# A change to a kernel

A Trainium2 kernel in raw Bass. Each change is traced through the code before it is run; then its result is given, and at the end why.

## The inputs

From the reference program:

~~~python
D_MODEL = 1024
BATCH = 1
SEQ = 128
DEPTH = 2
DEC_BATCH = 1
DEC_SEQ = 128
PAST_LEN = 128
GRID_W = 64
N_HEADS = 16
HEAD_DIM = D_MODEL // N_HEADS
D_DECAY_LORA = 64
D_AAA_LORA = 64
D_GATE_LORA = 128
GN_EPS = 64e-5
RMS_EPS = 1e-6
WIN_H = 8
WIN_W = 16
Q_COLS = 16
K_SPAN = Q_COLS + WIN_W
D_FF = 2816
N_EXPERTS = 8
TOP_K = 2
D_FF_EXPERT = 2816
ATTN_SCALE = HEAD_DIM ** -0.5
kernel_name = 'hybrid_rwkv7_natten_flow_step'
~~~

The reference program's inputs, by name, type and shape:

~~~text
x_prompt: float32 [1, 128, 1024]
x_sample: float32 [1, 128, 1024]
state_l0: float32 [1, 2, 16, 64, 64]
cache_k_l1: float32 [1, 16, 128, 64]
cache_v_l1: float32 [1, 16, 128, 64]
c: float32 [1, 1024]
c_ctx: float32 [1024]
l0_mod_w: float32 [1024, 6144]
l0_mod_b: float32 [6144]
l0_norm_mix_pre: float32 [1024]
l0_norm_mix_post: float32 [1024]
l0_norm_ffn_pre: float32 [1024]
l0_norm_ffn_post: float32 [1024]
l0_mu: float32 [6, 1024]
l0_wr: float32 [1024, 1024]
l0_wk: float32 [1024, 1024]
l0_wv: float32 [1024, 1024]
l0_wo: float32 [1024, 1024]
l0_w0: float32 [2, 1024]
l0_w1: float32 [2, 1024, 64]
l0_w2: float32 [2, 64, 1024]
l0_a0: float32 [2, 1024]
l0_a1: float32 [2, 1024, 64]
l0_a2: float32 [2, 64, 1024]
l0_g1: float32 [1024, 128]
l0_g2: float32 [128, 1024]
l0_k_k: float32 [1024]
l0_k_a: float32 [1024]
l0_r_k: float32 [16, 64]
l0_lnx_w: float32 [1024]
l0_lnx_b: float32 [1024]
l0_ffn_wg: float32 [1024, 2816]
l0_ffn_wu: float32 [1024, 2816]
l0_ffn_wd: float32 [2816, 1024]
l1_mod_w: float32 [1024, 6144]
l1_mod_b: float32 [6144]
l1_norm_mix_pre: float32 [1024]
l1_norm_mix_post: float32 [1024]
l1_norm_ffn_pre: float32 [1024]
l1_norm_ffn_post: float32 [1024]
l1_wqkv: float32 [1024, 3072]
l1_wo: float32 [1024, 1024]
l1_rpb: float32 [16, 15, 31]
l1_router_w: float32 [1024, 8]
l1_router_b: float32 [8]
l1_exp_wg: float32 [8, 1024, 2816]
l1_exp_wu: float32 [8, 1024, 2816]
l1_exp_wd: float32 [8, 2816, 1024]
~~~

## The kernel

This version passes the check below. Parts that the changes do not touch are left out, as marked.

~~~python
from contextlib import ExitStack
import concourse.bass as bass
import numpy as np
from concourse import mybir
F32 = mybir.dt.float32
F32R = mybir.dt.float32r
I32 = mybir.dt.int32
ALU = mybir.AluOpType
ACT = mybir.ActivationFunctionType
AX = mybir.AxisListType.X
P = 128
D = 1024
# ... lines 13 to 16 left out
TT = G * T
C = D // P
# ... lines 19 to 81 left out
class Order:
    def __init__(self, eng, sem):
        self.eng, self.sem, self.before, self.n, self.lead = eng, sem, 0, 0, 0
# ... lines 85 to 89 left out
        self.before, self.n, self.per = self.before + self.n, 0, per
        self.lead = self.before + i * per
    def leave(self, turns):
        if self.n != self.per:
# ... lines 94 to 102 stand in the diff
    with ExitStack() as ctx:
        def sb(name, cols, dt=F32):
            return ctx.enter_context(nc.sbuf_tensor(name, [P, cols], dt))[:, :]
        def sem(name):
            return ctx.enter_context(nc.semaphore(name))
        W = sb("W", W_COLS)
        XT = sb("XT", C * TT).rearrange("p (c t) -> p c t", c=C)
        HT = sb("HT", C * TT).rearrange("p (c t) -> p c t", c=C)
        B = [sb(f"B{i}", C * TT).rearrange("p (c t) -> p c t", c=C) for i in range(3)]
# ... lines 112 to 127 left out
        PS = [ctx.enter_context(nc.psum_tensor(f"PS{i}", [P, 512], F32))[:, :] for i in range(8)]
# ... lines 129 to 134 left out
        IDENT, ONES, HEADS = con("ident"), con("ones"), con("heads")
        SEEN = con("seen").rearrange("p (e k t) -> p e k t", e=2, k=2)
        PAIRM = con("pair").rearrange("p (e t) -> p e t", e=2)
        PAIRT = PAIRM[:, ::-1]
# ... lines 139 to 177 left out
        GB = [scratch(0, 8 * P).rearrange("p (q k t) -> p q k t", q=4, k=2) for _ in range(2)]
        GK = [scratch(0, 8 * P).rearrange("p (q k t) -> p q k t", q=4, k=2) for _ in range(2)]
        TN = [scratch(0, 4 * P).rearrange("p (q t) -> p q t", q=4) for _ in range(2)]
        TR = [scratch(0, 4 * P).rearrange("p (q t) -> p q t", q=4) for _ in range(2)]
        Z = [scratch(0, 4 * P).rearrange("p (q t) -> p q t", q=4) for _ in range(2)]
# ... lines 183 to 232 left out
        wo_sbuf = [sem(f"wo_sbuf{i}") for i in range(2)]
# ... lines 234 to 242 left out
        sq_ready, sum_ready, root_ready = sem("sq_ready"), sem("sum_ready"), sem("root_ready")
        h_ready, x_ready = sem("h_ready"), sem("x_ready")
        mixed_ready, hid_psum, hid_sbuf = sem("mixed_ready"), sem("hid_psum"), sem("hid_sbuf")
        prep_psum, prep_act, prep_pool, prep_dve = (sem("prep_psum"), sem("prep_act"), sem("prep_pool"),
                                                    sem("prep_dve"))
        chain_psum = [sem(f"chain_psum{i}") for i in range(2)]
        chain_sbuf = [sem(f"chain_sbuf{i}") for i in range(2)]
# ... lines 250 to 256 stand in the diff
                                                          sem("exp_ready"), sem("prob_ready"))
        probT_psum, probT_sbuf, att_psum, att_sbuf = (sem("probT_psum"), sem("probT_sbuf"), sem("att_psum"),
# ... lines 259 to 262 left out
        sel_ready, gather_psum = sem("sel_ready"), sem("gather_psum")
        selT_psum, selT_sbuf = sem("selT_psum"), sem("selT_sbuf")
# ... lines 265 to 270 stand in the diff
        for name, n in (("mod0", MOD_LOADS), ("ffn", FFN_LOADS), ("mod1", MOD_LOADS), ("exp", 0)):
            loads[name] = list(had)
# ... lines 273 to 281 left out
        def wo_tile(l, j, k):
            at = j * D + k * P
            if l == 0 and j >= 6:
                return B[2].rearrange("p c t -> p (c t)")[:, at - 6 * D:at - 6 * D + P]
# ... lines 286 to 289 left out
        def _(sp):
            def load(phase, m, src):
                s = (START[phase] + m) % RING
                sp.dma_start(W[:, s * LOAD:(s + 1) * LOAD], src).then_inc(slot_full[s], 16)
            def pair_block(c, p):
                src = a["w_rkv"][c] if isinstance(c, int) else \
                    a["w_rkv"][bass.ds(c, 1)].rearrange("a p n -> (a p) n")
                sp.dma_start(W[:, HALF * p:HALF * (p + 1)], src).then_inc(pair_full[p], 16)
            for m in range(MOD_LOADS):
                if m >= RING:
                    sp.wait_ge(lo_ready, 2 * (m - RING + 1))
                load("mod0", m, a["w_mod"][0, m])
            sp.wait_ge(lo_ready, 2 * MOD_LOADS)
            sp.dma_start(LORA, a["w_lora"]).then_inc(lora_full, 16)
            pair_block(0, 0)
            pair_block(1, 1)
            with sp.Fori(0, 3) as i:
                for p in range(2):
                    sp.wait_ge(prep_act, 4 * (2 * i + p) + 2)
                    pair_block(2 * i + p + 2, p)
            sp.wait_ge(prep_psum, 6 * (C - 1) + 3)
            sp.wait_ge(prep_dve, 6 * (C - 1) + 1)
            sp.dma_start(W[:, 0:6 * D], a["w_o"][0, :, 0:6 * D]).then_inc(wo_full[0], 16)
            sp.dma_start(B[2].rearrange("p c t -> p (c t)"), a["w_o"][0, :, 6 * D:8 * D]).then_inc(wo_full[1], 16)
            sp.wait_ge(state_ready, C)
            sp.wait_ge(state_out, 16 * C)
            sp.wait_ge(z_ready, C)
            for m in range(FFN_LOADS):
                if (START["ffn"] + m) % RING == 0 and m < RING:
                    sp.wait_ge(wo_psum[0], 4)
                if m >= RING:
                    sp.wait_ge(lo_ready, UNITS["ffn"] + 2 * (m - RING + 1))
                load("ffn", m, a["w_ffn"][m])
            for m in range(MOD_LOADS):
                sp.wait_ge(lo_ready, UNITS["mod1"] + 2 * (m - RING + 1))
                load("mod1", m, a["w_mod"][1, m])
            sp.wait_ge(lo_ready, UNITS["exp"])
            def attention_block(c, p, cols, full):
                src = a["w_qkv"][c][:, cols] if isinstance(c, int) else \
                    a["w_qkv"][bass.ds(c, 1), :, cols].rearrange("a p n -> (a p) n")
                sp.dma_start(W[:, HALF * p + cols.start:HALF * p + cols.stop], src).then_inc(full[p], 16)
# ... lines 331 to 334 left out
            sp.dma_start(W[:, WO1:W_COLS], a["w_o"][1]).then_inc(wo_full[1], 16)
            with sp.Fori(0, 3) as i:
                for p in range(2):
                    sp.wait_ge(qkv_psum, 2 * (2 * i + p) + 2)
                    attention_block(2 * i + p + 2, p, weights, apair_full)
                    sp.wait_ge(att_psum, 2 * i + p + 1)
                    attention_block(2 * i + p + 2, p, context, actx_full)
            sp.wait_ge(att_sbuf, C)
            sp.wait_ge(kv_out[0], 32 * C // 2)
            sp.wait_ge(kv_out[1], 32 * C // 2)
            def job(j, e, following, first=1):
                for m in range(first, FFN_LOADS + 1):
                    sp.wait_ge(lo_ready, 2 * FFN_LOADS * j + UNITS["exp"] + 2 * (m - RING + 1))
                    e, n = (e, m) if m < FFN_LOADS else (following, 0)
                    src = a["w_exp"][e, n] if isinstance(e, int) else \
                        a["w_exp"][bass.ds(e, 1), n].rearrange("a p n -> (a p) n")
                    load("exp", m, src)
            for m in range(RING):
                if (START["exp"] + m) % RING == WO1 // LOAD:
                    sp.wait_ge(wo_psum[1], 4)
                load("exp", m, a["w_exp"][0, m])
            job(0, 0, 1, RING)
            with sp.Fori(1, NE - 1) as j:
                job(j, j, j + 1)
            sp.wait_ge(jobs_ready, 1)
            def listed(j):
                return sp.value_load(JOBI[0:1, j], min_val=0, max_val=NE - 1)
            job(NE - 1, NE - 1, listed(slice(NE, NE + 1)))
# ... lines 363 to 371 stand in the diff
            def unit(phase, u, j, by_hi, by_lo):
                at = 2 * FFN_LOADS * j + UNITS[phase] + u
# ... lines 374 to 377 left out
            def modulation(l):
# ... lines 379 to 389 left out
                for t in range(MOD_TILES):
# ... lines 391 to 397 left out
                            return last
                        unit(phase, 4 * t + n, 0, lambda w: part(w, n == 0, False), lambda w: part(w, False, n == 3))
# ... lines 400 to 411 stand in the diff
                for b in range(4):
                    if b >= 2:
                        pe.wait_ge(wo_sbuf[l], b - 1)
                    for half in range(2):
                        for kc in range(C):
# ... lines 417 to 422 stand in the diff
                        blk[:, BLK:BLK + 384].rearrange("p (n m) -> p n m", n=3))
            def chain(e, c, k, ins):
                ins.then_inc(chain_psum[e], 1)
            def prep_rkv(c, r, p):
# ... lines 427 to 430 left out
                for n in range(2):
                    for kc in range(C):
                        last = mm(PS[4][:, TT * n:TT * n + TT], w[:, n, kc], B[n][:, kc],
                                  start=(kc == 0), stop=(kc == C - 1))
                last.then_inc(prep_psum, 1)
                for kc in range(C):
                    mm(PS[5][:, 0:TT], w[:, 2, kc], B[2][:, kc], start=(kc == 0), stop=(kc == C - 1))
# ... lines 438 to 447 left out
            def prep_norm(c):
                pe.wait_ge(prep_pool, 3 * c + 1)
                if not (isinstance(c, int) and c == 0):
                    pe.wait_ge(prep_dve, 6 * (c - 1) + 6)
                mm(PS[6][:, 0:TT], HEADS, SQ, start=True, stop=True).then_inc(prep_psum, 1)
            def prep_coef(c):
                pe.wait_ge(prep_pool, 3 * c + 3)
                pe.wait_ge(prep_dve, 6 * c + 2)
                mm(PS[6][:, 0:TT], HEADS, COEF, start=True, stop=True)
                for g in range(G):
                    last = nc.tensor.transpose(PS[6][:, TT + P * g:TT + P * g + P], RKV[:, 2, P * g:P * g + P],
                                               IDENT)
                last.then_inc(prep_psum, 1)
            def prep_hat(c):
                pe.wait_ge(prep_dve, 6 * c + 5)
                for n in range(4):
                    last = nc.tensor.transpose(PS[6][:, P * n:P * n + P], HATT[:, n], IDENT)
                last.then_inc(prep_psum, 1)
            def heads(q):
                hl, g = q // 2, q % 2
                return slice(N * hl, N * hl + N), slice(T * g, T * g + T)
            def gram(e, c, p, k):
                if k > 1 or not (isinstance(c, int) and c == 0):
                    pe.wait_ge(chain_sbuf[e], CH * c + k - 1)
                if k == 1:
                    pe.wait_ge(prep_pool, 3 * c + 3)
                for q in range(4):
                    rows, cs = heads(q)
                    bank = PS[2 * e + q // 2]
                    if k < 3:
                        lhs = (BT if k == 1 else KT)[p][rows, e, cs]
                        rhs = AR[p][e][rows, :, cs]
                        out = bank[:, 256 * (q % 2):256 * (q % 2) + 256].rearrange("p (k t) -> p k t", k=2)
                    else:
                        lhs, rhs = AR[p][e][rows, 0, cs], BT[p][rows, e, cs]
                        out = bank[:, P * (q % 2):P * (q % 2) + P]
# ... lines 484 to 500 stand in the diff
                pe.wait_ge(prep_dve, 6 * c + 5)
                for q in range(4):
# ... lines 503 to 508 left out
            def solve0(e, c):
                pe.wait_ge(chain_sbuf[e], CH * c + 14)
                for q in range(4):
                    last = mm(PS[2 * e][:, N * q:N * q + N], TR[e][:, q], RHS[e][:, q], start=True, stop=True)
# ... lines 513 to 515 left out
            def solve1(e, c):
                first, _ = halves(e)
                pe.wait_ge(chain_sbuf[e], CH * c + 15)
                for q in range(4):
                    last = mm(PS[2 * e + 1][:, N * q:N * q + N], GB[e][first, q, 0], U[e][first, q],
                              start=True, stop=True)
                last.then_inc(chain_psum[e], 1)
            def solve2(e, c):
                _, then = halves(e)
                pe.wait_ge(chain_sbuf[e], CH * c + 16)
# ... lines 526 to 529 left out
            def outputs(c, p):
                for e in range(2):
                    pe.wait_ge(chain_sbuf[e], CH * c + 17)
                pe.wait_ge(prep_dve, 6 * c + 6)
# ... lines 534 to 596 left out
            norm_sum(1)
            pe.wait_ge(lora_full, 16)
            w1 = LORA.rearrange("p (n k m) -> p n k m", n=3, k=C)
            for n in range(3):
                pe.wait_ge(mixed_ready, n + 1)
                for kc in range(C):
                    last = mm(PS[2 + n][:, 0:TT], w1[:, n, kc], B[n][:, kc], start=(kc == 0), stop=(kc == C - 1))
# ... lines 604 to 615 left out
            mix_step(7, 1, None, True)
            gn_mean(7)
# ... lines 618 to 624 stand in the diff
                    def run(w):
                        for g in range(groups):
                            for k in range(2):
                                for i, x in enumerate(parts):
# ... lines 629 to 635 left out
            def turn_hidden(base, s, groups):
                pe.wait_ge(hm_ready, base + s + 1)
                for g in range(groups):
                    for f in range(2):
                        at = T * (groups * f + g)
                        last = nc.tensor.transpose(PS[2 * (s % 2)][:, at:at + T], HM[:, g, P * f:P * f + P], IDENT)
# ... lines 642 to 674 left out
            for c in range(C):
                for g in range(G):
# ... lines 677 to 683 stand in the diff
                w = W[:, HALF * p:HALF * p + BLK].rearrange("p (n k m) -> p n k m", n=3, k=C)
                pe.wait_ge(apair_full[p], 16 * (r + 1))
# ... lines 686 to 697 left out
            def scores(c, p):
# ... lines 699 to 703 left out
                for hl in range(2):
                    rows = slice(N * hl, N * hl + N)
                    for g in range(G):
                        mm(PS[2 + hl][:, P * g:P * g + P], QK[p][rows, 0, T * g:T * g + T],
# ... lines 708 to 711 left out
            def attend(c, p, r):
# ... lines 713 to 718 left out
                for hl in range(2):
                    for n in range(3):
                        last = nc.tensor.transpose(PS[4 + hl][:, P * n:P * n + P], PN[:, hl, P * n:P * n + P], IDENT)
                last.then_inc(probT_psum, 1)
                if r is not None:
# ... lines 724 to 727 left out
                for hl in range(2):
                    rows = slice(N * hl, N * hl + N)
                    mm(PS[6][rows, 0:T], VA[p][:, 0, rows], PT[:, hl, 0:P], start=True, stop=True)
                    mm(PS[6][rows, T:2 * T], VA[p][:, 1, rows], PT[:, hl, P:2 * P], start=True, stop=False)
                    last = mm(PS[6][rows, T:2 * T], ctx_v[:, rows], PT[:, hl, 2 * P:3 * P], start=False, stop=True)
                last.then_inc(att_psum, 1)
            pe.wait_ge(h_ready, 3)
# ... lines 735 to 738 left out
                attend(2 * i + 1, 1, i + 1)
                attend(2 * i + 2, 0, i + 1)
# ... lines 741 to 747 stand in the diff
                for c in range(C):
                    last = nc.tensor.transpose(PS[2 * g + c // 4][:, P * (c % 4):P * (c % 4) + P],
                                               HT[:, c, T * g:T * g + T], IDENT)
# ... lines 751 to 758 left out
            ch = RT["CH"]
            mm(PS[5][:, 0:NE], SEEN[:, 0, 0], ch[:, 0], start=True, stop=True)
            mm(PS[5][:, NE:2 * NE], ONES, ch[:, 0], start=True, stop=False)
            mm(PS[5][:, NE:2 * NE], SEEN[:, 0, 0], ch[:, 1], start=False, stop=True)
            mm(PS[5][:, 2 * NE:3 * NE], ONES, ch[:, 0], start=True, stop=False)
            mm(PS[5][:, 2 * NE:3 * NE], ONES, ch[:, 1], start=False, stop=True).then_inc(place_psum, 1)
# ... lines 765 to 801 left out
        def _(act):
# ... lines 803 to 805 left out
            act.dma_start(XT, a["x"]).then_inc(x_in, 16)
# ... lines 807 to 809 left out
            def split(phase, u, j=0):
# ... lines 811 to 816 left out
                fn(HI[:, u % NBUF], raw_unit(phase, u), ACT.Copy).then_inc(hi_ready, 1)
            def condition(l):
# ... lines 819 to 821 left out
                fn(XHI[:, :, 0:G], COND, ACT.Copy).then_inc(cond_hi, 1)
            def modulation(l):
                def row(t):
# ... lines 825 to 827 left out
                    fn(ROW[t % 2][0:4], PS[t % 2][0:4], ACT.Copy).then_inc(row_sbuf, 1)
                for t in range(MOD_TILES):
                    for n in range(4):
                        split(f"mod{l}", 4 * t + n)
# ... lines 832 to 849 stand in the diff
            act.wait_ge(eps_ready, 1)
            norm(1, XT)
# ... lines 852 to 854 left out
            fn(HID[:, 1], PS[3][:, 0:TT], ACT.Copy).then_inc(hid_sbuf, 1)
            act.wait_ge(hid_psum, 3)
            fn(HID[:, 2], PS[4][:, 0:TT], ACT.Sigmoid).then_inc(hid_sbuf, 1)
            def prep_rkv(c, p):
# ... lines 859 to 862 left out
                fn(RKV[:, 0:2], PS[4].rearrange("p (n t) -> p n t", n=2), ACT.Copy)
                act.wait_ge(prep_psum, 6 * c + 2)
                if not first:
                    act.wait_ge(prep_dve, 6 * c)
                    act.wait_ge(z_ready, c - 1)
                fn(RKV[:, 2], PS[5][:, 0:TT], ACT.Copy)
                fn(GATE[p], PS[5][:, TT:2 * TT], ACT.Copy).then_inc(prep_act, 1)
            def prep_tanh(c, p):
                act.wait_ge(prep_psum, 6 * c + 3)
                act.wait_ge(prep_dve, 6 * c + 1)
# ... lines 873 to 880 left out
                fn(THA, THA, ACT.Identity, scale=-0.5, bias=BIASES[:, 3:4]).then_inc(prep_act, 1)
            def prep_root(c):
# ... lines 883 to 889 stand in the diff
                fn(PX, CUX, ACT.Exp).then_inc(prep_act, 1)
            def solve(e, c):
                def banks(k):
                    act.wait_ge(chain_psum[e], CH * c + k)
                return banks
            def right_side(e, c):
                act.wait_ge(chain_psum[e], CH * c + 14)
                for hl in range(2):
                    last = fn(RHS[e][:, 2 * hl:2 * hl + 2],
                              PS[2 * e + hl][:, 0:2 * N].rearrange("p (q i) -> p q i", q=2), ACT.Copy)
                last.then_inc(chain_sbuf[e], 1)
            def solve0(e, c):
                act.wait_ge(chain_psum[e], CH * c + 15)
                fn(U[e], PS[2 * e][:, 0:4 * N].rearrange("p (q i) -> p q i", q=4), ACT.Copy)\
                    .then_inc(chain_sbuf[e], 1)
            def solve1(e, c):
                then = slice(64, 128) if e == 0 else slice(0, 64)
                act.wait_ge(chain_psum[e], CH * c + 16)
                fn(WU[e][then], PS[2 * e + 1][then, 0:4 * N].rearrange("p (q i) -> p q i", q=4), ACT.Copy)\
                    .then_inc(chain_sbuf[e], 1)
            def outputs(c):
# ... lines 911 to 913 left out
                fn(SFIN, PS[7][:, TT:TT + 2 * N], ACT.Copy).then_inc(state_ready, 1)
                fn(YT, PS[7][:, 0:TT], ACT.Copy).then_inc(gn_sbuf, 1)
                act.wait_ge(state_ready, c + 1)
                dst = a["out_state"][c] if isinstance(c, int) else \
                    a["out_state"][bass.ds(c, 1)].rearrange("a p n -> (a p) n")
                act.dma_start(dst, SFIN).then_inc(state_out, 16)
# ... lines 920 to 922 left out
            def mix_step(c, prep, tail):
                if tail:
                    gn_root_(c - 1)
                if prep is not None:
                    prep_rkv(*prep)
                    prep_tanh(*prep)
                    prep_root(prep[0])
                    prep_exp(prep[0])
# ... lines 931 to 942 left out
                mix_step(2 * i + 2, (2 * i + 3, 1), True)
                order.leave(3)
# ... lines 945 to 952 stand in the diff
                def gate(s):
                    act.wait_ge(lo_used, 2 * FFN_LOADS * j + UNITS[phase] + gu_unit(s, 3) + 1)
# ... lines 955 to 959 left out
                def hidden(s):
# ... lines 961 to 963 left out
                    fn(HHI[:, :, 0:width], PS[2 * (s % 2)][:, 0:2 * width].rearrange("p (f t) -> p f t", f=2),
                       ACT.Copy).then_inc(hhi_ready, 1)
# ... lines 966 to 979 left out
            act.wait_ge(h_ready, 2)
            fn(XHI, HT, ACT.Copy).then_inc(xhi_ready, 1)
            swiglu("ffn", 0, 0, G)(NS - 1)
            act.wait_ge(lo_used, UNITS["mod1"])
            for g in range(G):
                for half in range(2):
# ... lines 986 to 999 stand in the diff
                if not isinstance(c, int) or c >= 2:
                    half = (c - p) * 8
                    act.wait_ge(kv_out[p], 2 * half)
                    act.wait_ge(att_psum, c - 1)
                fn(QK[p], PS[0].rearrange("p (n t) -> p n t", n=2), ACT.Copy).then_inc(qkv_sbuf, 1)
                act.wait_ge(qkv_psum, 2 * c + 2)
                fn(VA[p], PS[1][:, 0:TT].rearrange("p (g i) -> p g i", g=G), ACT.Copy).then_inc(qkv_sbuf, 1)
            def attend(c, nxt):
# ... lines 1008 to 1010 left out
                for hl in range(2):
                    for s, (lo, hi) in enumerate(((0, P), (P, 3 * P))):
                        last = fn(EX[:, hl, lo:hi], SC[:, hl, lo:hi], ACT.Exp, bias=NMX[:, hl, s:s + 1],
                                  accum_out=SUM[:, hl, s:s + 1])
                last.then_inc(exp_ready, 1)
                if nxt is not None:
# ... lines 1017 to 1020 left out
                for hl in range(2):
                    last = fn(PT[:, hl], PS[4 + hl][:, 0:3 * P], ACT.Copy)
                last.then_inc(probT_sbuf, 1)
                act.wait_ge(att_psum, c + 1)
                dst = B[1][:, c] if isinstance(c, int) else B[1][:, bass.ds(c, 1)].rearrange("p a t -> p (a t)")
                fn(dst, PS[6][:, 0:TT], ACT.Copy).then_inc(att_sbuf, 1)
            attend_in(0, 0)
            attend(0, (1, 1))
            with act.Fori(0, 3) as i:
                attend(2 * i + 1, (2 * i + 2, 0))
# ... lines 1031 to 1038 stand in the diff
                last = fn(HN[:, b // 2, 512 * (b % 2):512 * (b % 2) + 512], PS[b], ACT.Copy)
            last.then_inc(hn_sbuf, 1)
            act.wait_ge(logit_ready, 1)
            fn(RT["EXL"], RT["LG"], ACT.Exp).then_inc(logit_exp, 1)
            def gathered(j):
                act.wait_ge(gather_psum, j + 1)
                for b in range(2):
                    last = fn(XHI[:, 4 * b:4 * b + 4, 0:SLOTS], PS[1 + 2 * b].rearrange("p (c s) -> p c s", c=4),
                              ACT.Copy)
                last.then_inc(xhi_ready, 1)
            def job(j):
# ... lines 1050 to 1055 left out
                for half in range(2):
                    last = fn(YNAT[:, 0, 512 * half:512 * half + 512], PS[4 + half], ACT.Copy)
# ... lines 1058 to 1068 left out
            norm(8, ACC)
        @block.gpsimd
        def _(pool):
            order = Order(pool, pool_order)
            tt = nc.gpsimd.tensor_tensor
            def prep_keys(c, p):
# ... lines 1075 to 1077 left out
                pool.wait_ge(prep_dve, 6 * c + 1)
                kk = PP[p][:, 4:5].to_broadcast([P, TT])
# ... lines 1080 to 1086 stand in the diff
                pool.wait_ge(prep_act, 4 * c + 4)
                if not first:
                    pool.wait_ge(gn_psum, 3 * (c - 2) + 1)
                if not (isinstance(c, int) and c == 0):
                    for e in range(2):
# ... lines 1092 to 1097 stand in the diff
                    order(tt(THA[:, e], THA[:, e], KKN, ALU.mult))
                    tt(AR[p][e][:, 0], KKN, PX[:, e], ALU.mult)
# ... lines 1100 to 1103 left out
                    last = PW[:, e, end:end + 1].to_broadcast([P, T])
                    tt(HATT[:, 2 * e], BT[p][:, e, 0:T], last, ALU.mult)
                    order(tt(HATT[:, 2 * e + 1], KT[p][:, e, 0:T], last, ALU.mult))
                order(tt(COEF, kin[:, 0], kin[:, 1], ALU.add))
                order(tt(COEF, COEF, RKV[:, 0], ALU.mult))
                tt(COEF, COEF, PP[p][:, 7:8].to_broadcast([P, TT]), ALU.mult).then_inc(prep_pool, 1)
            def prep(c, p):
# ... lines 1111 to 1123 stand in the diff
                order(nc.gpsimd.memset(BIAS[p][:, :, 2 * P:3 * P], 0.0))
            def bias(c, r, p):
# ... lines 1126 to 1129 left out
                tt(BIAS[p][:, :, P:2 * P], raw, con("window").unsqueeze(1).to_broadcast([P, 2, P]), ALU.add)\
                    .then_inc(bias_ready, 1)
            def leave(c, p):
                pool.wait_ge(qkv_sbuf, 2 * c + 2)
                for name, src in (("out_k", QK[p][:, 1, 0:T]), ("out_v", VA[p][:, 0])):
                    dst = a[name][c] if isinstance(c, int) else a[name][bass.ds(c, 1)].rearrange("a p n -> (a p) n")
                    pool.dma_start(dst, src).then_inc(kv_out[p], 16)
# ... lines 1137 to 1144 left out
        def _(dve):
# ... lines 1146 to 1162 left out
            def gains(l):
                dve.wait_ge(col_in, 16)
                dve.wait_ge(mod_psum, MOD_TILES * (l + 1))
                b = col(f"mod_b{l}").unsqueeze(2).to_broadcast([P, 6 * C, G])
                order(tt(MOD[:, l], PS[2][:, 0:12 * C].rearrange("p (j g) -> p j g", g=G), b, ALU.add))
                for n, (name, at, add) in enumerate((("pre_mix", 1, 1.0), ("post_mix", 2, 0.0), ("pre_ffn", 4, 1.0),
                                                     ("post_ffn", 5, 0.0))):
                    g = col(f"{name}{l}").unsqueeze(2).to_broadcast([P, C, G])
                    last = stt(GAIN[:, l, n], MOD[:, l, C * at:C * at + C], add, g, ALU.add, ALU.mult)
                last.then_inc(mod_ready, 1)
                dve.wait_ge(mod_ready, l + 1)
            def norm_pre(n, l, k):
                dve.wait_ge(root_ready, n)
                order(nc.vector.reciprocal(RSTD, RMS))
                order(tt(B[1], XT, RSTD.unsqueeze(1).to_broadcast([P, C, TT]), ALU.mult))
                for c in range(C):
                    for g in range(G):
                        cs = slice(T * g, T * g + T)
                        last = ts(HT[:, c, cs], B[1][:, c, cs], GAIN[:, l, k, c, g:g + 1],
                                  MOD[:, l, (0 if k == 0 else 3) * C + c, g:g + 1], ALU.mult, ALU.add)
                last.then_inc(h_ready, 1)
            def norm_post(n, l, k, src, order=order):
                dve.wait_ge(root_ready, n)
                order(nc.vector.reciprocal(RSTD, RMS))
                order(tt(B[1], src, RSTD.unsqueeze(1).to_broadcast([P, C, TT]), ALU.mult))
                for c in range(C):
                    for g in range(G):
# ... lines 1190 to 1196 stand in the diff
            gains(0)
            for n, (name, at, f, b) in enumerate((("w0", 0, 0.5, 0.0), ("w0", C, 0.5, 0.0), ("a0", 0, 0.5, 0.0),
# ... lines 1199 to 1201 left out
                last = ts(PAIR[:, :, n], col(name)[:, at:at + C], f, b, ALU.mult, ALU.add)
            order(last)
            norm_pre(1, 0, 0)
            dve.wait_ge(h_ready, 1)
            hh = HT.rearrange("p c (g t) -> p (c g) t", g=G)
            xx = XX.rearrange("p (n t) -> p n t", t=T)
            tt(xx[:, :, 1:T - 1], hh[:, :, 0:T - 2], hh[:, :, 2:T], ALU.add)
# ... lines 1209 to 1212 left out
            for n, v in enumerate((1, 4, 5, 0, 2, 3)):
                if n >= 3:
                    dve.wait_ge(hid_psum, n - 2)
                for c in range(C):
                    last = stt(B[n % 3][:, c], xc[:, c], col("mu")[:, C * v + c:C * v + c + 1], HT[:, c],
                               ALU.mult, ALU.add)
                last.then_inc(mixed_ready, 1)
            dve.wait_ge(mixed_ready, 6)
            def prep_params(c, r, p):
# ... lines 1222 to 1227 left out
                nc.vector.tensor_copy(PP[p].unsqueeze(1), PAIR[:, cs]).then_inc(prep_dve, 1)
            def prep_floor(c):
                dve.wait_ge(prep_psum, 6 * c + 4)
                ts(SQ, PS[6][:, 0:TT], 1e-24, None, ALU.max).then_inc(prep_dve, 1)
            def prep_unit(c):
                dve.wait_ge(prep_act, 4 * c + 3)
                order(nc.vector.reciprocal(RROOT, ROOT))
                stt(KKN, KKR, -1.0, RROOT, ALU.mult, ALU.mult).then_inc(prep_dve, 1)
            def prep_scan(c):
                dve.wait_ge(prep_act, 4 * c + 2)
                for e in range(2):
                    for g in range(G):
                        cs = slice(T * g, T * g + T)
                        x, y = LD[:, e, cs], CUM[:, e, cs]
                        if e:
                            x, y = x[:, ::-1], y[:, ::-1]
                        last = nc.vector.tensor_tensor_scan(y, ONES, x, CENTRE, ALU.mult, ALU.add)
                last.then_inc(prep_dve, 1)
            def prep_bonus(c, p):
                dve.wait_ge(prep_psum, 6 * c + 5)
                tt(BONUS[p], PS[6][:, 0:TT], RKV[:, 2], ALU.mult)
                nc.vector.tensor_copy(VN[p], PS[6][:, TT:2 * TT].rearrange("p (g i) -> p g i", g=G))\
                    .then_inc(prep_dve, 1)
            def prep_hat(c, p):
                dve.wait_ge(prep_psum, 6 * c + 6)
                nc.vector.tensor_copy(HATN[p], PS[6].rearrange("p (n j) -> p n j", n=4)).then_inc(prep_dve, 1)
            def gram(e, c, k):
                dve.wait_ge(chain_psum[e], CH * c + k)
                if k < 3:
                    dst = (GB if k == 1 else GK)[e]
                    m = SEEN[:, e].rearrange("p k t -> p (k t)").unsqueeze(1).to_broadcast([P, 2, 2 * P])
                    for hl in range(2):
                        last = tt(dst[:, 2 * hl:2 * hl + 2].rearrange("p q k t -> p q (k t)"),
                                  PS[2 * e + hl].rearrange("p (q x) -> p q x", q=2), m, ALU.mult)
# ... lines 1262 to 1282 stand in the diff
                tt(U[e][then], U[e][then], PS[2 * e][then, 0:4 * N].rearrange("p (q i) -> p q i", q=4), ALU.add)\
                    .then_inc(chain_sbuf[e], 1)
            def gn_centre(c):
                dve.wait_ge(gn_psum, 3 * c + 2)
                order(stt(YC, PS[7][:, 0:TT], -1.0 / N, YT, ALU.mult, ALU.add))
                tt(YQ, YC, YC, ALU.mult).then_inc(gn_sbuf, 1)
            def gn_tail(c, p):
# ... lines 1290 to 1292 left out
                order(ts(YS, YS, PP[p][:, 8:9], PP[p][:, 9:10], ALU.mult, ALU.add))
                order(tt(YS, YS, BONUS[p], ALU.add))
                dst = HT[:, c] if isinstance(c, int) else HT[:, bass.ds(c, 1)].rearrange("p a t -> p (a t)")
                tt(dst, YS, GATE[p], ALU.mult).then_inc(z_ready, 1)
            def mix_step(c, p, prep, tail):
# ... lines 1298 to 1303 left out
                if prep is not None:
                    prep_params(prep[0], prep[2], prep[1])
                for e in range(2):
                    gram(e, c, 2)
                for e in range(2):
# ... lines 1309 to 1314 stand in the diff
                    for e in range(2):
# ... lines 1316 to 1322 stand in the diff
                    prep_hat(*prep[:2])
                for e in range(2):
# ... lines 1325 to 1332 stand in the diff
            with dve.Fori(0, 3) as i:
                order.enter(i, STEPS_DVE_MIX)
# ... lines 1335 to 1340 left out
            norm_post(2, 0, 1, B[0])
# ... lines 1342 to 1580 left out
~~~

## The check

Each version is built for the chip and then run in the instruction-level simulator with its race detector on. The run must end, and the outputs must be finite and agree with the reference within bounds. A version can fail by a data race, a semaphore race, a deadlock, NaN or inf, wrong values, a read of memory that it has not written, or a refusal by the build. The simulator fills memory that was never written with NaN and refuses most reads of bytes that still belong to an earlier tile.

## Change 1, to the kernel above

~~~diff
--- before.py
+++ after.py
@@ -94,9 +94,9 @@
             raise ValueError(f"the loop has {self.n} steps, not {self.per}")
         self.before += turns * self.per
         self.n, self.lead = 0, self.before
-STEPS_DVE_MIX = 16
+STEPS_DVE_MIX = 12
 STEPS_ACT_MIX = 6
-STEPS_POOL_MIX = 22
+STEPS_POOL_MIX = 26
 STEPS_DVE_ATT = 4
 STEPS_DVE_JOB = 1
 def build(nc, a):
@@ -250,7 +250,7 @@
         gn_psum, gn_sbuf, gn_root, z_ready = sem("gn_psum"), sem("gn_sbuf"), sem("gn_root"), sem("z_ready")
         state_ready, state_out = sem("state_ready"), sem("state_out")
         gu_psum, sg_ready, yn_psum, yt_psum = sem("gu_psum"), sem("sg_ready"), sem("yn_psum"), sem("yt_psum")
-        yt_sbuf = sem("yt_sbuf")
+        YT_BANKS = (1, 0, 2, 3)
         qkv_psum, qkv_sbuf, bias_ready = sem("qkv_psum"), sem("qkv_sbuf"), sem("bias_ready")
         kv_out = [sem(f"kv_out{i}") for i in range(2)]
         score_psum, score_ready, exp_ready, prob_ready = (sem("score_psum"), sem("score_ready"),
@@ -265,6 +265,9 @@
         ey_psum, ey_sbuf, scat_psum, scat_acc = sem("ey_psum"), sem("ey_sbuf"), sem("scat_psum"), sem("scat_acc")
         y_out, moe_done = sem("y_out"), sem("moe_done")
         dve_order, last_order, act_order, pool_order = sem("dve_order"), sem("last_order"), sem("act_order"), sem("pool_order")
+        natural_psum = [sem(f"natural_psum{e}") for e in range(2)]
+        natural_sbuf = [sem(f"natural_sbuf{e}") for e in range(2)]
+        turned_ready = [sem(f"turned_ready{e}") for e in range(2)]
         AHEAD = 2
         CH = 17
         loads, had = {}, [0] * RING
@@ -363,9 +366,10 @@
             over = sp.value_load(JOBI[0:1, NJ:NJ + 1], min_val=0, max_val=NOVER)
             with sp.Fori(0, over) as j:
                 job(j + NE, listed(bass.ds(j + NE, 1)), listed(bass.ds(j + NE + 1, 1)))
-            sp.wait_ge(x_ready, 4)
-            sp.dma_start(a["out_x"], XT).then_inc(y_out, 16)
-            sp.wait_ge(y_out, 16)
+            for b in range(4):
+                sp.wait_ge(x_ready, 4 * 3 + b + 1)
+                sp.dma_start(a["out_x"][:, 2 * b:2 * b + 2], XT[:, 2 * b:2 * b + 2]).then_inc(y_out, 16)
+            sp.wait_ge(y_out, 4 * 16)
         @block.tensor
         def _(pe):
             mm = nc.tensor.matmul
@@ -400,12 +404,18 @@
                     if t:
                         turn(t - 1)
                 turn(MOD_TILES - 1)
-            def norm_sum(n):
-                pe.wait_ge(sq_ready, n)
-                for c in range(C):
-                    last = mm(PS[1][:, 0:TT], ONES, B[1][:, c], start=(c == 0), stop=(c == C - 1))
-                last.then_inc(sum_ready, 1)
+            def norm_part(n, i, b, squares):
+                pe.wait_ge(sq_ready, 4 * (n - 1) + i + 1)
+                for k in range(2):
+                    last = mm(PS[1][:, 0:TT], ONES, squares[:, 2 * b + k], start=(i == 0 and k == 0),
+                              stop=(i == 3 and k == 1))
+                if i == 3:
+                    last.then_inc(sum_ready, 1)
+            def norm_sum(n, chunks=range(4)):
+                for i, b in enumerate(chunks):
+                    norm_part(n, i, b, B[1])
             def project_out(l, src):
+                squares = B[1 + l]
                 pe.wait_ge(wo_full[l], 16 * (l + 1))
                 if l == 0:
                     pe.wait_ge(wo_full[1], 16)
@@ -417,6 +427,9 @@
                             last = mm(PS[2 + b % 2][:, TT * half:TT * half + TT], wo_tile(l, 2 * b + half, kc),
                                       src[:, kc], start=(kc == 0), stop=(kc == C - 1))
                     last.then_inc(wo_psum[l], 1)
+                    if b:
+                        norm_part(2 + 4 * l, b - 1, b - 1, squares)
+                norm_part(2 + 4 * l, 3, 3, squares)
             def wblock(p):
                 blk = W[:, HALF * p:HALF * (p + 1)]
                 return (blk[:, 0:BLK].rearrange("p (n k m) -> p n k m", n=3, k=C),
@@ -484,17 +497,20 @@
                     last = mm(out, lhs, rhs, start=True, stop=True)
                 last.then_inc(chain_psum[e], 1)
             def level_z(e, c, n):
-                pe.wait_ge(chain_sbuf[e], CH * c + 2 * n + 1)
+                pe.wait_ge(natural_sbuf[e], 5 * c + n)
                 for q in range(4):
                     last = mm(PS[2 * e][:, P * q:P * q + P], GB[e][:, q, 0], TN[e][:, q], start=True, stop=True)
                 last.then_inc(chain_psum[e], 1)
             def level_d(e, c, n):
                 pe.wait_ge(chain_sbuf[e], CH * c + 2 * n + 2)
+                if n == 1:
+                    pe.wait_ge(turned_ready[e], c + 1)
                 if n < 5:
                     for q in range(4):
-                        mm(PS[2 * e + 1][:, P * q:P * q + P], TR[e][:, q], Z[e][:, q], start=True, stop=True)
+                        last = mm(PS[2 * e][:, P * q:P * q + P], TR[e][:, q], Z[e][:, q], start=True, stop=True)
+                    last.then_inc(natural_psum[e], 1)
                 for q in range(4):
-                    last = mm(PS[2 * e][:, P * q:P * q + P], Z[e][:, q], TR[e][:, q], start=True, stop=True)
+                    last = mm(PS[2 * e + 1][:, P * q:P * q + P], Z[e][:, q], TR[e][:, q], start=True, stop=True)
                 last.then_inc(chain_psum[e], 1)
             def right_side(e, c, p):
                 pe.wait_ge(chain_sbuf[e], CH * c + 13)
@@ -618,7 +634,6 @@
             gn_var(7)
             pe.wait_ge(z_ready, C)
             project_out(0, HT)
-            norm_sum(2)
             norm_sum(3)
             def gate_up(phase, base, j, s, n, groups):
                 def by(parts):
@@ -677,7 +692,7 @@
                     last = nc.tensor.transpose(PS[c // 2][:, TT * (c % 2) + T * g:TT * (c % 2) + T * g + T],
                                                YNAT[:, g, P * c:P * c + P], IDENT)
             last.then_inc(yt_psum, 1)
-            norm_sum(4)
+            norm_sum(4, YT_BANKS)
             modulation(1)
             norm_sum(5)
             def qkv(c, r, p):
@@ -741,7 +756,6 @@
             attend(7, 1, None)
             pe.wait_ge(att_sbuf, C)
             project_out(1, B[1])
-            norm_sum(6)
             norm_sum(7)
             pe.wait_ge(h_ready, 4)
             for g in range(G):
@@ -832,18 +846,26 @@
                         if n == 2 and t:
                             row(t - 1)
                 row(MOD_TILES - 1)
-            def norm(n, src, free=None):
-                fn(B[1], src, ACT.Square).then_inc(sq_ready, 1)
+            def square(b, src, dst=B[1]):
+                fn(dst[:, 2 * b:2 * b + 2], src, ACT.Square).then_inc(sq_ready, 1)
+            def norm_root(n):
                 act.wait_ge(sum_ready, n)
                 if n >= 2:
-                    act.wait_ge(x_ready if n % 2 else h_ready, n // 2)
+                    act.wait_ge(x_ready if n % 2 else h_ready, 4 * (n // 2) if n % 2 else n // 2)
                 fn(RMS, PS[1][:, 0:TT], ACT.Sqrt, scale=1.0 / D, bias=BIASES[:, 0:1]).then_inc(root_ready, 1)
+            def norm(n, src):
+                for b in range(4):
+                    if src is XT and n > 1:
+                        act.wait_ge(x_ready, 4 * (n // 2 - 1) + b + 1)
+                    square(b, src[:, 2 * b:2 * b + 2])
+                norm_root(n)
             def wo_out(l):
                 for b in range(4):
                     act.wait_ge(wo_psum[l], b + 1)
-                    fn(B[0][:, 2 * b:2 * b + 2], PS[2 + b % 2].rearrange("p (c t) -> p c t", c=2), ACT.Copy)\
-                        .then_inc(wo_sbuf[l], 1)
-                act.wait_ge(wo_sbuf[l], 4)
+                    bank = PS[2 + b % 2].rearrange("p (c t) -> p c t", c=2)
+                    square(b, bank, B[1 + l])
+                    fn(B[0][:, 2 * b:2 * b + 2], bank, ACT.Copy).then_inc(wo_sbuf[l], 1)
+                norm_root(2 + 4 * l)
             condition(0)
             modulation(0)
             act.wait_ge(x_in, 16)
@@ -883,7 +905,7 @@
                 act.wait_ge(prep_dve, 6 * c + 2)
                 fn(ROOT, SQ, ACT.Sqrt).then_inc(prep_act, 1)
             def prep_exp(c):
-                act.wait_ge(prep_dve, 6 * c + 4)
+                act.wait_ge(prep_dve, 6 * c + 3)
                 fn(PW, CUM, ACT.Exp)
                 act.wait_ge(prep_pool, 3 * c + 2)
                 fn(PINV, CUM, ACT.Exp, scale=-1.0)
@@ -945,8 +967,6 @@
             mix_step(7, None, True)
             gn_root_(7)
             wo_out(0)
-            norm(2, B[0])
-            act.wait_ge(x_ready, 1)
             norm(3, XT)
             def swiglu(phase, base, j, groups):
                 width = T * groups
@@ -986,14 +1006,13 @@
                     last = fn(YNAT[:, g, 512 * half:512 * half + 512], PS[4 + 2 * g + half], ACT.Copy)
             last.then_inc(yn_sbuf, 1)
             act.wait_ge(yt_psum, 1)
-            for b in range(4):
-                last = fn(B[0][:, 2 * b:2 * b + 2], PS[b].rearrange("p (c t) -> p c t", c=2), ACT.Copy)
-            last.then_inc(yt_sbuf, 1)
-            act.wait_ge(yt_sbuf, 1)
-            norm(4, B[0])
+            for b in YT_BANKS:
+                bank = PS[b].rearrange("p (c t) -> p c t", c=2)
+                fn(B[0][:, 2 * b:2 * b + 2], bank, ACT.Copy)
+                square(b, bank)
+            norm_root(4)
             condition(1)
             modulation(1)
-            act.wait_ge(x_ready, 2)
             norm(5, XT)
             def attend_in(c, p):
                 act.wait_ge(qkv_psum, 2 * c + 1)
@@ -1031,8 +1050,6 @@
                 attend(2 * i + 2, (2 * i + 3, 1))
             attend(7, None)
             wo_out(1)
-            norm(6, B[0])
-            act.wait_ge(x_ready, 3)
             norm(7, XT)
             act.wait_ge(hn_psum, 1)
             for b in range(4):
@@ -1080,7 +1097,7 @@
                 order(tt(KKR, RKV[:, 1], kk, ALU.mult))
                 tt(SQ, KKR, KKR, ALU.mult).then_inc(prep_pool, 1)
             def prep_shift(c):
-                pool.wait_ge(prep_dve, 6 * c + 4)
+                pool.wait_ge(prep_dve, 6 * c + 3)
                 tt(CUX, CUM, LD, ALU.subtract).then_inc(prep_pool, 1)
             def prep_factors(c, p):
                 first = isinstance(c, int) and c < 2
@@ -1092,6 +1109,7 @@
                         pool.wait_ge(chain_psum[e], CH * (c - 1) + 3)
                 if not (isinstance(c, int) and c == 0):
                     pool.wait_ge(prep_psum, 6 * c)
+                pool.wait_ge(prep_dve, 6 * c + 4)
                 kin = THW
                 for e in range(2):
                     order(tt(kin[:, e], kin[:, e], RKV[:, 1], ALU.mult))
@@ -1111,13 +1129,23 @@
                 prep_keys(c, p)
                 prep_shift(c)
                 prep_factors(c, p)
+            def pair_inverse(c):
+                for e in range(2):
+                    pool.wait_ge(chain_sbuf[e], CH * c + 1)
+                    order(tt(TR[e], GB[e][:, :, 0], PAIRT[:, e].unsqueeze(1).to_broadcast([P, 4, P]), ALU.mult))
+                    tt(TR[e], TR[e], IDENT.unsqueeze(1).to_broadcast([P, 4, P]), ALU.add)\
+                        .then_inc(turned_ready[e], 1)
             prep(0, 0)
+            pair_inverse(0)
             prep(1, 1)
             with pool.Fori(0, 3) as i:
                 order.enter(i, STEPS_POOL_MIX)
+                pair_inverse(2 * i + 1)
                 prep(2 * i + 2, 0)
+                pair_inverse(2 * i + 2)
                 prep(2 * i + 3, 1)
                 order.leave(3)
+            pair_inverse(C - 1)
             pool.wait_ge(h_ready, 3)
             for p in range(2):
                 nc.gpsimd.memset(BIAS[p][:, :, 0:P], 0.0)
@@ -1190,7 +1218,8 @@
                         cs = slice(T * g, T * g + T)
                         last = stt(XT[:, c, cs], B[1][:, c, cs], GAIN[:, l, k, c, g:g + 1], XT[:, c, cs],
                                    ALU.mult, ALU.add)
-                last.then_inc(x_ready, 1)
+                    if c % 2:
+                        last.then_inc(x_ready, 1)
             condition(0)
             for u in range(2 * MOD_LOADS):
                 split("mod0", u)
@@ -1262,21 +1291,27 @@
                     last.then_inc(chain_sbuf[e], 1)
                     return
                 for hl in range(2):
-                    tt(TN[e][:, 2 * hl:2 * hl + 2], PS[2 * e + hl][:, 0:2 * P].rearrange("p (q t) -> p q t", q=2),
+                    last = tt(
+                       TN[e][:, 2 * hl:2 * hl + 2], PS[2 * e + hl][:, 0:2 * P].rearrange("p (q t) -> p q t", q=2),
                        PAIRM[:, e].unsqueeze(1).to_broadcast([P, 2, P]), ALU.mult)
-                order(tt(TR[e], GB[e][:, :, 0], PAIRT[:, e].unsqueeze(1).to_broadcast([P, 4, P]), ALU.mult))
-                eye = IDENT.unsqueeze(1).to_broadcast([P, 4, P])
-                tt(TN[e], TN[e], eye, ALU.add)
-                tt(TR[e], TR[e], eye, ALU.add).then_inc(chain_sbuf[e], 1)
+                last.then_inc(chain_sbuf[e], 1)
+                dve.wait_ge(chain_sbuf[e], CH * c + 3)
+                tt(TN[e], TN[e], IDENT.unsqueeze(1).to_broadcast([P, 4, P]), ALU.add)\
+                    .then_inc(natural_sbuf[e], 1)
             def level_z(e, c, n):
                 dve.wait_ge(chain_psum[e], CH * c + 2 * n + 2)
                 tt(Z[e], PS[2 * e].rearrange("p (q t) -> p q t", q=4),
                    LEVEL[:, e, n - 1].unsqueeze(1).to_broadcast([P, 4, P]), ALU.mult).then_inc(chain_sbuf[e], 1)
             def level_d(e, c, n):
+                if n < 5:
+                    dve.wait_ge(natural_psum[e], 4 * c + n)
+                    tt(TN[e], TN[e], PS[2 * e].rearrange("p (q t) -> p q t", q=4), ALU.add)\
+                        .then_inc(natural_sbuf[e], 1)
+                if n == 1:
+                    dve.wait_ge(turned_ready[e], c + 1)
                 dve.wait_ge(chain_psum[e], CH * c + 2 * n + 3)
-                if n < 5:
-                    tt(TN[e], TN[e], PS[2 * e + 1].rearrange("p (q t) -> p q t", q=4), ALU.add)
-                tt(TR[e], TR[e], PS[2 * e].rearrange("p (q t) -> p q t", q=4), ALU.add).then_inc(chain_sbuf[e], 1)
+                tt(TR[e], TR[e], PS[2 * e + 1].rearrange("p (q t) -> p q t", q=4), ALU.add)\
+                    .then_inc(chain_sbuf[e], 1)
             def solve2(e, c):
                 then = slice(64, 128) if e == 0 else slice(0, 64)
                 dve.wait_ge(chain_psum[e], CH * c + 17)
@@ -1309,6 +1344,7 @@
                     gram(e, c, 3)
                 if prep is not None:
                     prep_floor(prep[0])
+                    prep_scan(prep[0])
                 for n in range(1, 6):
                     for e in range(2):
                         level_z(e, c, n)
@@ -1316,7 +1352,6 @@
                         level_d(e, c, n)
                     if prep is not None and n == 1:
                         prep_unit(prep[0])
-                        prep_scan(prep[0])
                     if prep is not None and n == 4:
                         prep_bonus(*prep[:2])
                 if prep is not None:
@@ -1325,8 +1360,8 @@
                     solve2(e, c)
             prep_params(0, 0, 0)
             prep_floor(0)
+            prep_scan(0)
             prep_unit(0)
-            prep_scan(0)
             prep_bonus(0, 0)
             prep_hat(0, 0)
             mix_step(0, 0, (1, 1, 0), False)
~~~

### Trace

1. Hunks in order.
- `STEPS_DVE_MIX` goes 16→12 and `STEPS_POOL_MIX` 22→26.
- `yt_sbuf` goes and `YT_BANKS` comes; `natural_psum`, `natural_sbuf` and `turned_ready` are new.
- SP stores `out_x` in four pieces on `x_ready` 13..16.
- PE: `norm_part` sums squares by chunk pairs into PS[1], and `project_out` calls it; `level_z`/`level_d` swap banks and waits; separate `norm_sum(2)` and `norm_sum(6)` go.
- ACT: `square`, `norm_root`, `norm` and `wo_out` are restructured (squares go to B[1] or B[2]); `prep_exp` waits 6c+3; the `yt` copies are reordered.
- Pool: `prep_shift` waits 6c+3, `prep_factors` also 6c+4, and `pair_inverse` is new.
- DVE: `norm_post` increments `x_ready` four times, `gram` 3 drops TR, `level_d` is split, and `prep_scan` precedes `prep_unit`.

2. Step counts. DVE `gram` k=3 loses one `order(...)` per e, so 2 per mix step and 4 per two-step loop body: 16−4=12. `pair_inverse` holds one `order` for each e, so 2 per call and 4 per body: 22+4=26. Both constants agree.

3. Does every `prep_dve` waiter still name the right event? The new order per c is params 6c+1, floor +2, scan +3, unit +4, bonus +5, hat +6. `prep_exp` and `prep_shift` need CUM, so 6c+3 is right. `prep_factors` needs KKN and gains 6c+4 ahead of its first use of KKN. `prep_root` waits +2, `prep_coef` +2, PE `prep_hat` +5 and `outputs` +6, all unchanged events. The early scan keeps its own wait, `prep_act` 4c+2, which follows `prep_exp(c-1)` on ACT, and that had waited `prep_pool` 3(c−1)+2. So the old CUM readers in `prep_exp` and `prep_shift` are finished.

4. Can PW or PX now be overwritten too early, since `prep_exp` no longer waits for unit? ACT runs `prep_root` first, which needs floor, hence PE `prep_norm`, hence `prep_pool` 3c+1, which follows the factors of c−1 on Pool. Closed for the printed readers.

5. The chain counts for c=0. `chain_sbuf`: gram 1,2,3; z of n gives 2n+2; d of n gives 2n+3, ending at 13; then 14 to 17. The number of increments is unchanged. `natural_sbuf`: the identity add gives 1, and `level_d` n=1..4 gives 2..5; PE waits `5*c+n`, thus 1..5. For c=7 the wait at n=5 is 40, and 8×5=40 arrive. `natural_psum`: four per c, and DVE waits `4*c+n`, so 1..4 at c=0 and 29..32 at c=7. `turned_ready[e]` rises once per c and is waited at c+1.

6. Banks for e=0. PE `level_z` n=1 writes PS[0] after natural_sbuf 1, after DVE's gram-3 reads of PS[0] and PS[1] (DVE waits `chain_sbuf` 3 before the identity add). DVE forms Z from PS[0] and signals 4. PE `level_d` waits 4, writes the natural update to PS[0], signals, then writes the turned update to PS[1]. DVE reads PS[0] while PE may write PS[1]: different banks, no collision. PE `level_z` n=2 writes PS[0] only after natural_sbuf 2, while DVE may read PS[1]. PE `level_d` n=2 writes PS[1] after `chain_sbuf` 6, which follows DVE's n=1 TR add (5). At n=5 the natural half is skipped on both sides.

7. Operands within a level. The TN add waits natural_psum n; the only TN reader, PE `level_z` n, was earlier in PE order, and the skill's TensorE page says matmuls complete in program order. The TR add waits `chain_psum` 2n+3, after both matmul groups that read TR. Z is rewritten after `chain_psum` 2n+4, later than both its readers.

8. Who writes TR first? Pool, after `chain_sbuf` CH*c+1, which is DVE's gram-1 write of GB. PE and DVE both wait `turned_ready` c+1 at n=1 before touching TR. Could Pool overwrite TR of c−1 still in use by `solve0`? DVE's gram 1 of c follows `solve2(c-1)`, whose wait is `chain_psum` 17, after `solve0`. Could DVE overwrite GB while Pool reads it? DVE has waited `turned_ready` before the next c. Pool's in-place pair is separated by `order`. All operands are SBUF, so the skill's ban on PSUM for GpSimd is respected. IDENT and PAIRM must be loaded before Pool reads them; their load waits are left out, but Pool follows DVE through `chain_sbuf`.

9. Does `pair_inverse(c)` ahead of `prep(c+1)` close a cycle? It needs only gram 1 of c, and PE's gram 1 needs `prep_pool` 3c+3, issued earlier on Pool. DVE's floor for c+1 stands after its gram 3. `level_d` n=1 needs `turned_ready`, earlier than prep(c+1). `prep_factors(c+1)` needs unit, after `level_d` 1, which needs no factors of c+1. Trips 0, i=0 (c=1, 2) and the final `pair_inverse(7)` all follow this order. PE's `mix_step` order is left out; its gram 1 must precede `prep_norm(c+1)`, and nothing printed contradicts that.

10. Norm counters. Each n gives four `sq_ready`; PE waits `4*(n-1)+i+1`, for n=2 that is 5..8 and for n=8, 29..32. Only i=3 signals `sum_ready`. PS[1] starts at i=0,k=0 and stops at i=3,k=1; interleaved projection matmuls use PS[2] and PS[3], other banks, so the `has_written` clearing in the skill's PSUM page does not cross. `x_ready` is 4, 8, 12, 16 after norms 2, 4, 6, 8; `norm(3)` waits 1..4, `norm(5)` 5..8, `norm(7)` 9..12, and SP 13..16. Any hidden old wait on `x_ready` before an XT read would be weaker, but DVE's `norm_pre` waits `root_ready`, which now includes all four.

11. Does ACT squaring chunk b into B[1] race DVE's `norm_post`, still running? DVE signals after odd c=2b+1, when it has finished reading chunks 2b and 2b+1 of B[1] and writing XT there. Later DVE chunks are disjoint. The next full write of B[1] follows `root_ready`, after PE's sum.

12. `wo_out`: square and then Copy read one bank; `wo_sbuf` comes from the later Copy, so PE reuses the bank safely. For l=0, B[1] is free after the last `prep_rkv`, and B[2] still holds weights, untouched. For l=1, B[1] is the projection's source, so squares go to B[2]. Whether other data lives in B[2] then is in left-out lines; printed uses end with layer 0. DVE reads B[0] after `root_ready`, which follows the copies on ACT's FIFO.

13. Norm 4. PS[1] holds transposed chunks 2 and 3, and PE would overwrite it with sums. `YT_BANKS = (1, 0, 2, 3)` has ACT copy and square bank 1 before the first `sq_ready` of that norm, so PE's first write to PS[1] is late enough, and `norm_sum(4, YT_BANKS)` takes chunks in the same order. `modulation(1)` follows all four parts.

14. Stores: XT chunks 2b, 2b+1 go out after `x_ready` 13+b, and the wait for 64 covers four increments of 16.

15. Weighing: counts, banks and queues close on the printed lines. The riskiest new access is Pool's write of TR beside PE and DVE; `pe.wait_ge(turned_ready[e], c + 1)` and its DVE twin close it. What remains is left-out storage sharing and PE order. The forecast is a pass.

Verdict before the run: it passes the check (chance of passing: 84 in 100).

### Result

The version passed the check.

## Why change 1 passed

A near version failed with a data race:

~~~text
RaceCondition: Single-core race (core 0)
READ(W) without proper synchronization with prior op WRITE(W) which is DVE instruction #145, but this READ is only synchronized with DVE instructions through #144.
Prior Instruction I-9179 : DVE TensorScalarPtr wait:S[prep_act]>=2 out=[dt.float32@W_set+15892:[[25600, 128], [1, 128]]] in=[dt.float32@CON_set+128:[[2706, 128], [1, 128]], 38.81796222160854, dt.float32@W_set+15380:[[25600, 128], [1, 128]]] op0=AluOpType.mult reverse0=False op1=AluOpType.add reverse1=False apply_transpose=False is_tensor_scalar_addr=False is_scalar_tensor_tensor=True is_tensor_tensor_scan=True negate_second_output=False 
[cut]
~~~

From that version to this one:

~~~diff
--- before.py
+++ after.py
@@ -1361,6 +1361,6 @@
             prep_params(0, 0, 0)
             prep_floor(0)
+            prep_scan(0)
             prep_unit(0)
-            prep_scan(0)
             prep_bonus(0, 0)
             prep_hat(0, 0)
~~~

The place most easily broken is the renumbering of `prep_dve`. `prep_exp` and `prep_shift` both read CUM and now wait `6 * c + 3`, a bare count. It means "scan finished" only if DVE issues the scan no later than its third increment for that c; here the order is params, floor, scan, unit, and that order is written twice: in `mix_step` for later c, and in the prologue for c=0. In the passing version both have scan third: `prep_floor(0)`, `prep_scan(0)`, `prep_unit(0)`.

The near version left the prologue as floor, unit, scan, so count 3 was reached by `prep_unit(0)` and the scan gave 4. The message fits. Its writer waits `S[prep_act]>=2`, which is `prep_scan`'s `4 * c + 2` at c=0, and it is the scan instruction #145. The reader is synchronized only through #144, which by issue order is the last instruction of `prep_unit(0)`. The reader is cut off; it is likely the `prep_exp` or `prep_shift` read of CUM.

KKN, produced by unit, stays covered by the added `pool.wait_ge(prep_dve, 6 * c + 4)`. The deciding rule comes from the code: which increment a count stands for follows from the order in which the engine issues the increments. The message confirms it. The swapped order on a chip: not run.

The trace in hindsight. The forecast was right. Step 3 decided it: params 6c+1, floor +2, scan +3, unit +4, bonus +5, hat +6 all recount correctly. It did not run the c=0 prologue lines separately, which is exactly where the near version broke; for c=0 they give 1, 2, 3, 4 as stated. The step 5 and step 10 counts also hold (29..32 for `natural_psum` at c=7; 29..32 for `sq_ready` at n=8). Steps 8, 9 and 12 rested partly on left-out lines: the constant loads, PE's `mix_step` order, and other uses of B[2] in layer 1. The pass settles those doubts for the simulator, not for the chip.

To carry over. When a change reorders producers that share one counting semaphore and lowers a waiter's count to match, check every place that issues the sequence, the unrolled prologue as well as the loop helper, and recount which increment each wait meets.
